# A change to a kernel

A Trainium2 kernel in Tile. Each change is traced through the code before it is run; then its result is given, and at the end why.

## The inputs

From the reference program:

~~~python
D_MODEL = 1024
BATCH = 1
SEQ = 1024
DEPTH = 1
DEC_BATCH = 1
DEC_SEQ = 32
PAST_LEN = 512
CHUNK = 64
HG_HEADS = 4
HG_DK = 128
HG_DV = 128
HG_QK_WIDTH = HG_HEADS * HG_DK
HG_WIDTH = HG_HEADS * HG_DV
ML_HEADS = 4
ML_DK = 128
ML_DV = 128
ML_QK_WIDTH = ML_HEADS * ML_DK
ML_WIDTH = ML_HEADS * ML_DV
XA_HEADS = 4
XA_DH = 128
XA_WIDTH = XA_HEADS * XA_DH
N_MEM = 256
N_BRANCH = 3
BRANCH_WIDTH = 512
D_FF = 2816
CONV_W = 3
NORM_EPS = 1e-6
IN_SPLITS = (HG_QK_WIDTH, HG_QK_WIDTH, HG_WIDTH, HG_WIDTH,
             ML_QK_WIDTH, ML_QK_WIDTH, ML_WIDTH, ML_WIDTH, ML_HEADS, ML_HEADS,
             XA_WIDTH, N_BRANCH * D_MODEL)
N_IN = (2 * HG_QK_WIDTH + 2 * HG_WIDTH + 2 * ML_QK_WIDTH + 2 * ML_WIDTH
        + 2 * ML_HEADS + XA_WIDTH + N_BRANCH * D_MODEL)
kernel_name = 'hgrn2_mlstm_memxattn_convffn_stream_step'
~~~

The reference program's inputs, by name, type and shape:

~~~text
x_prompt: float32 [1, 1024, 1024]
x_sample: float32 [1, 32, 1024]
state_hgrn: float32 [1, 1, 4, 128, 128]
state_mlstm_C: float32 [1, 1, 4, 128, 128]
state_mlstm_n: float32 [1, 1, 4, 128]
state_mlstm_m: float32 [1, 1, 4]
state_ffn_conv: float32 [1, 1, 2, 2816]
cache_mem_k: float32 [1, 1, 256, 4, 128]
cache_mem_v: float32 [1, 1, 256, 4, 128]
mem_prompt: float32 [1, 256, 1024]
norm1: float32 [1, 1024]
w_in: float32 [1, 1024, 7688]
b_in: float32 [1, 7688]
ml_fgate_bias: float32 [1, 4]
hg_lb_logits: float32 [2, 512]
hg_norm: float32 [1, 512]
ml_norm: float32 [1, 512]
mem_norm: float32 [1, 1024]
w_mem_kv: float32 [1, 1024, 1024]
w_branch: float32 [1, 3, 512, 1024]
w_out: float32 [1, 1024, 1024]
norm2: float32 [1, 1024]
w_up: float32 [1, 1024, 5632]
ffn_conv_w: float32 [1, 3, 2816]
ffn_conv_b: float32 [1, 2816]
w_down: float32 [1, 2816, 1024]
final_norm: float32 [1024]
~~~

## The kernel

This version passes the check below. Parts that the changes do not touch are left out, as marked.

~~~python
from contextlib import ExitStack
import numpy as np
import concourse.bass as bass
import concourse.tile as tile
from concourse import mybir
from concourse.masks import make_identity
from concourse._compat import with_exitstack
F32 = mybir.dt.float32
F32R = mybir.dt.float32r
U8 = mybir.dt.uint8
AF = mybir.ActivationFunctionType
ALU = mybir.AluOpType
AX = mybir.AxisListType
P = 128
D = 1024
KD = 8
TP = 1024
TS = 32
T = TP + TS
NG = 3
GW = T // NG
QW = 264
H = 4
# ... lines 24 to 26 left out
NF = FF // P
# ... lines 28 to 40 left out
C_LB = 100
C_CW = 108
C_CB = C_CW + 3 * NF
C_CS = C_CB + NF
C_BIF = C_CS + 2 * NF
C_FGB = C_BIF + 1
C_SM = C_FGB + 1
NPAR = C_SM + 1
# ... lines 49 to 53 left out
class Flow:
    def __init__(self):
        self.now, self.chains, self.done = 0.0, [], {}
    def start(self, gen, lat=0.0, need=None, key=None):
        self.chains.append([self.now + lat, need, gen, key])
        self.pump()
    def mark(self, key, lat=0.0):
        self.done[key] = self.now + lat
# ... lines 62 to 68 left out
    def _step(self, c):
        try:
            cost, lat, need = next(c[2])
# ... lines 72 to 87 left out
    def unit(self, cost):
        self.now += cost
        self.pump()
    def wait(self, *keys):
        for key in keys:
            while key not in self.done:
                ready = [t for t in (self._ready(c) for c in self.chains) if t is not None]
                self.now = max(self.now, min(ready))
                self.pump()
@with_exitstack
def stream_step(ctx: ExitStack, tc, I, O):
    nc = tc.nc
    V, S, G, PE = nc.vector, nc.scalar, nc.gpsimd, nc.tensor
    fl = Flow()
    cst = ctx.enter_context(tc.tile_pool(name="cst", bufs=1))
    wp = ctx.enter_context(tc.tile_pool(name="wp", bufs=RING))
    sp = ctx.enter_context(tc.tile_pool(name="sp", bufs=NS))
    jp = ctx.enter_context(tc.tile_pool(name="jp", bufs=NJ))
    mp = ctx.enter_context(tc.tile_pool(name="mp", bufs=2))
    dp = ctx.enter_context(tc.tile_pool(name="dp", bufs=1, space=bass.MemoryType.DRAM))
    pg = ctx.enter_context(tc.tile_pool(name="pg", bufs=4, space=bass.MemoryType.PSUM))
    pj = ctx.enter_context(tc.tile_pool(name="pj", bufs=4, space=bass.MemoryType.PSUM))
# ... lines 110 to 112 left out
    def slot(name, dt=F32R):
        return sp.tile([P, T], dt, tag="S", name=name)
    def bank(name):
        return pj.tile([P, 512], F32, tag="pj", name=name)
    def gbank(name):
        return pg.tile([P, 512], F32, tag="pg", name=name)
    def gcols(g):
        return slice(g * GW, (g + 1) * GW)
    def qcols(q):
        return slice(q * QW, (q + 1) * QW)
# ... lines 123 to 131 left out
    par = cst.tile([P, NPAR], F32, name="par")
    ones2 = cst.tile([P, 2], F32, name="ones2")
    G.memset(ones2, 1.0)
    def col(i, n=1):
        return par[:, i:i + n]
    def rsqrt_into(ap, y, a, t, inv):
        V.tensor_scalar(out=a, in0=ap, scalar1=inv, scalar2=EPS, op0=ALU.mult, op1=ALU.add)
        S.activation(t, a, AF.Sqrt)
        V.reciprocal(y, t)
        V.scalar_tensor_tensor(out=t, in0=y, scalar=-0.5, in1=y, op0=ALU.mult, op1=ALU.mult)
        V.tensor_tensor(out=t, in0=t, in1=a, op=ALU.mult)
        V.scalar_tensor_tensor(out=y, in0=t, scalar=1.5, in1=y, op0=ALU.add, op1=ALU.mult)
# ... lines 144 to 151 left out
    def prep(n, fn):
        preps.append((n, fn))
        return len(preps) - 1
    def ahead(i):
        used = sum(n for n, _ in preps[i:made[0]])
        while made[0] < len(preps) and (made[0] <= i or used + preps[made[0]][0] <= RING + extra[0]):
            preps[made[0]][1]()
            used += preps[made[0]][0]
            made[0] += 1
# ... lines 161 to 164 left out
        t = wp.tile([P, HK], F32, tag="wr", name=name, bufs=4)
# ... lines 166 to 175 left out
        V.tensor_tensor(out=lo, in0=src, in1=hi.bitcast(F32), op=ALU.subtract)
    def load_w(src, name, tiles=optile):
        wh, wl = tiles(name + "h")[:, 0:KD * P], tiles(name + "l")[:, 0:KD * P]
        for i in range(2):
            c = slice(i * HK, (i + 1) * HK)
            split(wh[:, c], wl[:, c], raw_w(src[:, c], f"{name}s{i}"))
        return wh.rearrange("p (k n) -> p k n", n=P), wl.rearrange("p (k n) -> p k n", n=P)
    jobs = []
    def job(run):
        jobs.append(run)
    ORD = (1, 2, 6, 5, 7, 3, 4)
    def operands(nm, w1, w2, tiles=optile):
        raws, sums, ops = {}, {}, {}
        def add(n, a, b, out=None):
# ... lines 190 to 193 left out
        def make(p):
            def go():
                if p == 1:
                    for i, w in enumerate((w1, w2)):
                        for kh in range(2):
                            raws[i, kh] = raw_w(w[:, kh * HK:(kh + 1) * HK], f"{nm}r{i}{kh}")
                a11, a12, a21, a22 = raws[0, 0], raws[0, 1], raws[1, 0], raws[1, 1]
                if p == 6:
                    sums[1] = add("s1", a21, a22)
                    sums[2] = add("s2", sums[1], a11)
                src = (a11 if p == 1 else a12 if p == 2 else a22 if p == 4 else sums[2] if p == 6
                       else add("s3", a11, a21) if p == 7 else sums[1] if p == 5
                       else add(None, sums[2], a12, out=sums[2]))
                o = tiles(f"{nm}o{p}")
                split(o[:, 0:HK], o[:, HK:2 * HK], src)
                ops[p] = o[:, 0:2 * HK].rearrange("p (a k n) -> p a k n", a=2, n=P)
            return go
        first = [prep(1, make(p)) for p in ORD][0]
        return first, ops
    def seven(nm, first, ops, ub, cps, dst, bias=(None, None), need=(), hook=None):
        banks = {}
        for n, p in enumerate(ORD):
            ahead(first + n)
            o = ops[p]
            for cp in cps:
                if p == 1 and need:
                    fl.wait(need[cp])
# ... lines 221 to 226 left out
                for src, d in dst(m, 2 * cp + int(p in (6, 5, 7, 3))):
                    if p in (1, 6, 5, 4):
                        sc = -1.0 if p == 4 else 1.0
                        if bias[m] is None:
                            S.activation(d, ps[:, src], AF.Copy, scale=sc)
                        else:
                            S.activation(d, ps[:, src], AF.Identity, bias=bias[m], scale=sc)
                    else:
                        V.tensor_tensor(out=d, in0=d, in1=ps[:, src], op=ALU.add if p == 2 else ALU.subtract)
                fl.unit(QU / 2)
            if hook is not None:
                hook(p)
    def rstd_cols(cols, srcs, nm, lat):
        sub = [[(o, min(P, w - o)) for o in range(0, w, P)] for _, w in cols]
        n3 = len(sub[0])
        bb = [bank(f"{nm}b{s}") for s in range(2)]
        ps = bb[0][:, 448:460].rearrange("p (s i two) -> p s i two", s=2, two=2)
        rs = mp.tile([P, 2, 3], F32, tag="grs", name=nm + "rs")
        G.memset(rs, 1.0)
        for s, (c0, _) in enumerate(cols):
            for i, (o, n) in enumerate(sub[s]):
                for k, src in enumerate(srcs[s]):
                    PE.matmul(ps[:n, s, i], src[:, o:o + n], ones2, start=k == 0, stop=k == len(srcs[s]) - 1)
# ... lines 250 to 252 left out
        y = rsqrt(rs.rearrange("p a b -> p (a b)"), 6, nm, 1.0 / D)
        yield 0.22 * 6, lat, None
        for s in range(2):
            for i, (o, n) in enumerate(sub[s]):
                PE.matmul(bb[s][:, o:o + n], y[:n, 3 * s + i:3 * s + i + 1].broadcast_to([n, P]), ident[:n, :n],
                          start=True, stop=True)
        return bb
    def blocks(cp):
        return [((2 * cp + s) * QW, QW) for s in range(2)]
    def put(nm, cp, p, t, ub, neg=False):
        h, l = (quads(slot(f"{nm}{cp}{p}{x}")) for x in "hl")
        if neg:
            S.activation(h, t, AF.Copy, scale=-1.0)
            V.scalar_tensor_tensor(out=l, in0=t, scalar=-1.0, in1=h.bitcast(F32), op0=ALU.mult, op1=ALU.subtract)
# ... lines 267 to 269 left out
    def put_sums(nm, cp, b11, b12, b21, b22, ub, lat):
        t = b11
        V.tensor_tensor(out=t, in0=b12, in1=b11, op=ALU.subtract)
        put(nm, cp, 5, t, ub)
        yield 0.0, 2 * lat, None
        V.tensor_tensor(out=b12, in0=b22, in1=b12, op=ALU.subtract)
        V.tensor_tensor(out=t, in0=t, in1=b22, op=ALU.subtract)
# ... lines 277 to 280 left out
        put(nm, cp, 3, b22, ub, neg=True)
        yield 0.0, lat, None
        V.scalar_tensor_tensor(out=t, in0=t, scalar=-1.0, in1=b21, op0=ALU.mult, op1=ALU.subtract)
        put(nm, cp, 4, t, ub)
        yield 0.0, 2.5, None
    def norm_operands(nm, cp, src, gain, srcs, ub, lat, step):
        bb = yield from rstd_cols(blocks(cp), srcs, f"{nm}{cp}", lat)
        def raw(kh, s):
            r = src[2 * cp + s, kh]
            for k in range(4):
                V.scalar_tensor_tensor(out=r[:, k], in0=r[:, k], scalar=col(gain + 4 * kh + k),
                                       in1=bb[s][:, 0:QW], op0=ALU.mult, op1=ALU.mult)
# ... lines 293 to 300 left out
        yield 0.0, step, None
        b22 = raw(1, 1)
        yield 0.0, step, None
        yield from put_sums(nm, cp, b11, b12, b21, b22, ub, step)
    mem_f = [jt(f"memf{i}", D) for i in range(2)]
    mem_s = [mp.tile([P, T], F32, tag="tot", name=f"mems{i}", bufs=2)[:, 0:D] for i in range(2)]
    mg = [slot(f"memg{i}", F32)[:, 0:D].rearrange("p (k m) -> p k m", m=NM) for i in range(2)]
    bbm = mp.tile([P, NM], F32, tag="kc", name="bbm", bufs=1)
    def mem_prep(i):
        def go():
            t = wp.tile([P, KD * P], F32, tag="op", name=f"wm{i}")
# ... lines 312 to 328 stand in the diff
                    S.activation(mg[k // 4][:, k % 4], src, AF.Copy, scale=col(C_MN + k))
                else:
                    V.tensor_scalar(out=mg[k // 4][:, k % 4], in0=src, scalar1=col(C_MN + k), scalar2=None,
                                    op0=ALU.mult)
            G.tensor_tensor(out=mem_s[0], in0=mem_f[0], in1=mem_f[0], op=ALU.mult)
            V.tensor_tensor(out=mem_s[1], in0=mem_f[1], in1=mem_f[1], op=ALU.mult)
            sq = mem_s[0]
            G.tensor_tensor(out=sq, in0=sq, in1=mem_s[1], op=ALU.add)
            for w in (D // 2, D // 4):
                G.tensor_tensor(out=sq[:, 0:w], in0=sq[:, 0:w], in1=sq[:, w:2 * w], op=ALU.add)
        return go
    mem_w, grow = {}, []
    def mem_rstd():
        ps = gbank("memss")
        for i in range(2):
            PE.matmul(ps[:, 2 * i:2 * i + 2], mem_s[0][:, i * P:(i + 1) * P], ones2, start=True, stop=True)
        y = rsqrt(ps[:, 0:4:2], 2, "mem", 1.0 / D)
        yield 0.43, 3.3, None
        bb = gbank("membb")
        for i in range(2):
            PE.matmul(bb[:, i * P:(i + 1) * P], y[:, i:i + 1].broadcast_to([P, P]), ident, start=True, stop=True)
        S.copy(bbm, bb[:, 0:NM])
        yield 0.43, 0.0, None
    XN = [P, P, P, P, 16]
    x_t, u1 = {}, [{}, {}]
    def x_load(cp, i, eng):
        x_t[cp, i] = slot(f"x{cp}{i}", F32)[:, 0:D] if cp else jt(f"x{cp}{i}", D)
        t0 = 2 * QW * cp + i * P
        eng.dma_start(x_t[cp, i][:XN[i]], I["x"][t0:t0 + XN[i]])
    def x_norm(cp):
        b = {}
        for kh in range(2):
            for s in range(2):
                b[s, kh] = quads(jt(f"xb{s}{kh}") if cp and s == 0 else slot(f"xb{cp}{s}{kh}", F32))
        ss = mp.tile([P, 16], F32, tag="ssn", name=f"x{cp}ss", bufs=2)
        G.memset(ss, 1.0)
        for i, n in enumerate(XN):
            x = x_t[cp, i]
            junk = mp.tile([P, D], mybir.dt.bfloat16, tag="pe", name=f"junk{cp}{i}", bufs=4)
            S.activation(junk[:n], x[:n], AF.Square, accum_out=ss[:n, i:i + 1])
            y = rsqrt(ss[:, i:i + 1], 1, f"x{cp}{i}", 1.0 / D)
            V.scalar_tensor_tensor(out=x[:n], in0=x[:n], scalar=y[:n, 0:1], in1=grow[0][:n], op0=ALU.mult, op1=ALU.mult)
            yield 0.0, 2.0, None
            for kh in range(2):
                ps = bank(f"xp{cp}{i}{kh}").rearrange("p (k t) -> p k t", k=4)
                for k in range(4):
                    kk = 4 * kh + k
                    PE.transpose(ps[:, k, 0:n], x[:n, kk * P:(kk + 1) * P], ident[:n, :n])
                t0 = i * P
                for s in range(2):
                    lo, hi = max(t0, s * QW), min(t0 + n, (s + 1) * QW)
                    if lo < hi:
                        S.copy(b[s, kh][:, :, lo - s * QW:hi - s * QW], ps[:, :, lo - t0:hi - t0])
# ... lines 382 to 387 stand in the diff
    kml = jt("kml", H * NM, F32R).rearrange("p (h m) -> p h m", h=H)
    vmh = jt("vmh", 2 * H * DH, F32R).rearrange("p (a v) -> p a v", a=2)
    vml = jt("vml", 2 * H * DH, F32R).rearrange("p (a v) -> p a v", a=2)
    def mem_tr(h, kv):
        pt = bank(f"pmt{h}").rearrange("p (a v) -> p a v", a=4)
        for a in range(2):
            PE.transpose(pt[:, a], kv[:, a * P:(a + 1) * P], ident)
        c = slice(h * P, (h + 1) * P)
        S.copy(vmh[:, :, c], pt[:, 0:2])
        V.tensor_tensor(out=vml[:, :, c], in0=pt[:, 0:2], in1=vmh[:, :, c].bitcast(F32), op=ALU.subtract)
        yield 0.3, 1.0, None
    kvs = [slot("kv" + t).bitcast(F32)[:, 0:D].rearrange("p (h m) -> p h m", h=H)
           for t in ("oh", "ol")]
    def mem_evac(i, ps):
        h = i % H
        kv = kvs[i // H][:, h]
        V.tensor_tensor(out=kv, in0=ps[:, 0:NM], in1=bbm, op=ALU.mult)
        if h == H - 1:
            nc.gpsimd.dma_start(O["mem_k" if i < H else "mem_v"], kvs[i // H])
        if i < H:
            S.copy(kmh[:, h], kv)
            V.tensor_tensor(out=kml[:, h], in0=kv, in1=kmh[:, h].bitcast(F32), op=ALU.subtract)
        else:
            yield 0.0, 3.0, None
            yield from mem_tr(h, kv)
    def mem_job(i):
        e = prep(1, mem_prep(i))
        def run():
            ahead(e)
            w = mem_w[i]
            ps = bank(f"pm{i}")
            for a in range(2):
                if a:
                    fl.unit(1.8)
                for k in range(4):
                    PE.matmul(ps[:, 0:NM], w[:, 4 * a + k], mg[a][:, k], start=a + k == 0, stop=a + k == 4)
            if i == 2:
                fl.start(mem_rstd(), 0.0, key="bbm")
            fl.start(mem_evac(i, ps), 0.0, need="bbm")
# ... lines 427 to 437 stand in the diff
    mneg = cst.tile([P, P], F32, name="mneg")
    outm = cst.tile([H, 2], F32, name="outm")
    ffo = cst.tile([P, NF, 4], F32, name="ffo")
    lb = cst.tile([P, 6, H], F32, name="lb")
    def load_consts():
        mraw = jt("mraw", NMASK)
# ... lines 444 to 458 stand in the diff
    UK = ("u0", "u1")
    def z_pair(m1, m2, begin, end, part=None, hook=None):
        nm = f"z{m1}_{m2}"
        at = {}
        for cps in part or ((0, 1),):
            first, ops = operands(f"{nm}c{cps[0]}", I["w_in"][m1], I["w_in"][m2])
            def run(cps=cps, first=first, ops=ops):
                if "t" not in at:
                    at["t"] = begin()
                t = at["t"]
                seven(f"{nm}c{cps[0]}", first, ops, u1, cps, lambda m, q: [(slice(0, QW), t[m][:, qcols(q)])],
                      (col(C_BIN + m1), col(C_BIN + m2)), UK, hook)
                if 1 in cps:
                    end()
            yield run
    def z(*a):
        for run in z_pair(*a):
            job(run)
    def silu(t, nm):
        sg = mp.tile([P, T], F32, tag="tot", name="sg" + nm, bufs=2)
        S.activation(sg, t, AF.Sigmoid)
        V.tensor_tensor(out=t, in0=t, in1=sg, op=ALU.mult)
    part = [dp.tile([P, KD, T], F32, name=f"part{i}") for i in range(2)]
    BR = (2, 0, 1)
    os_ = {}
    def os_load(br, home, heads=range(H)):
        for h in heads:
            r = mp.tile([P, T], F32, tag="tot", name=f"or{br}{h}", bufs=2)
# ... lines 487 to 491 left out
    def next_gate(*keys):
        br, j = glist.pop(0)
        last = not glist
        ts = []
        def begin():
            fl.wait(*keys)
            if last:
                fl.wait(*[f"{b}o{h}" for b in "hm" for h in range(H)])
            ts.extend(jt(f"gt{br}{j + i}", T) for i in range(2))
            return ts
        def end():
            for i, t in enumerate(ts):
                S.activation(t, t, AF.Sigmoid)
                nc.gpsimd.dma_start(g_d[br, j + i], t)
        hook = None
        if last:
            def hook(p):
# ... lines 509 to 514 stand in the diff
            ts = []
            for h in hs:
                nm = f"x{h}"
                q = jt(nm + "q", T)
                xq[h] = [q, None, None, None, 0]
                ts.append(q)
            return ts
        return begin
    def xq_end(hs):
        def end():
            for h in hs:
                nm = f"x{h}"
                kc = mp.tile([P, NM], F32, tag="kc", name=nm + "kc", bufs=1)
                nc.gpsimd.dma_start(kc, I["cache_k"][:, h])
                vc = mp.tile([P, 2, DH], F32, tag="vc", name=nm + "vc", bufs=1)
                nc.gpsimd.dma_start(vc, I["cache_v"][:, h * DH:(h + 1) * DH].rearrange("(a p) v -> p a v", p=P))
                qs = mp.tile([P, TS], F32, tag="qs", name=nm + "qs")
                S.copy(qs, xq[h][0][:, TP:T])
                xq[h][1:4] = qs, kc, vc
                fl.mark(f"xq{h}", 1.5)
        return end
    def attend(h, pr):
        q, qs, kc, vc, _ = xq[h]
# ... lines 538 to 542 left out
        plb = bank(nm + "l")
        pl = plb.rearrange("p (a m) -> p a m", a=2)
        cols = slice(cs[0][0], cs[0][0] + w)
        if pr < 4:
            qc = mp.tile([P, NM * 2], F32R, tag="qc", name=nm + "qc", bufs=2)
# ... lines 548 to 550 left out
        for i, (t0, _) in enumerate(cs):
            if pr < 4:
                c = slice(i * n, (i + 1) * n)
                PE.matmul(pl[:, i], qh[:, c], kmh[:, h], start=True, stop=False)
                PE.matmul(pl[:, i], qh[:, c], kml[:, h], start=False, stop=False)
                PE.matmul(pl[:, i], ql[:, c], kmh[:, h], start=False, stop=True)
            else:
                PE.matmul(pl[:n, i], qs, kc, start=True, stop=True)
        st = mp.tile([P, 4, 2], F32, tag="xst", name=nm + "st", bufs=4)
        V.reduce_max(out=st[:n, 0, 0:nc_], in_=pl[:n, 0:nc_], axis=AX.X)
        V.tensor_scalar(out=st[:n, 1, 0:nc_], in0=st[:n, 0, 0:nc_], scalar1=-XSCALE, scalar2=None, op0=ALU.mult)
        pe = mp.tile([P, 2, NM], F32, tag="pe", name=nm + "pe", bufs=4)
        for i in range(nc_):
            S.activation(pe[:n, i], pl[:n, i], AF.Exp, bias=st[:n, 1, i:i + 1], scale=XSCALE,
                         accum_out=st[:n, 2, i:i + 1])
        V.reciprocal(st[:n, 3, 0:nc_], st[:n, 2, 0:nc_])
# ... lines 567 to 569 left out
        tp = bank(nm + "t").rearrange("p (a t) -> p a t", a=2)
        for i in range(nc_):
            for a in range(2):
                PE.transpose(tp[:, a, i * P:i * P + n], pe[:n, i, a * P:(a + 1) * P], ident[:n, :n])
        pt = mp.tile([P, T], F32R, tag="tot", name=nm + "pt", bufs=2)
# ... lines 575 to 578 left out
        else:
            tf = pt.bitcast(F32)[:, 0:2 * n].rearrange("p (a t) -> p a t", a=2)
            S.copy(tf, tp[:, :, 0:n])
# ... lines 582 to 586 left out
        else:
            for a in range(2):
                PE.matmul(po[:, 0:w], vc[:, a], tf[:, a], start=a == 0, stop=a == 1)
        S.copy(q[:, cols], po[:, 0:w])
        xq[h][4] += 1
        if xq[h][4] == 5:
            nc.gpsimd.dma_start(o_d[2, h], q)
            fl.mark(f"xo{h}", 3.0)
        yield 0.8, 1.5, None
    def attend_lane(lane):
        todo = [(h, pr) for h in (2, 3, 0, 1) for pr in range(5)]
        for h, pr in todo[lane::3]:
            yield 0.0, 0.0, f"xq{h}"
            yield from attend(h, pr)
# ... lines 601 to 606 stand in the diff
        fl.start(attend_done(), 0.0, key="att")
    def attend_done():
# ... lines 609 to 616 stand in the diff
            ps = bank(f"{nm}{gi}").rearrange("p (a d) -> p a d", a=4)
            n = grp[0][1]
            for i, (t0, _) in enumerate(grp):
                PE.transpose(ps[:n, i], src[:, t0:t0 + n], ident)
            evac(4 * gi, len(grp), n, ps[:n, 0:len(grp)])
    def finish(rows, gate, gcol, br, h):
        for gi, grp in enumerate(GROUPS):
            ps = bank(f"fin{br}{h}{gi}")
            n = grp[0][1]
            w = n * len(grp)
            for i in range(len(grp)):
                PE.transpose(ps[:, i * n:(i + 1) * n], rows[:n, 4 * gi + i, 0:P], ident[:n, :n])
# ... lines 629 to 632 left out
    def hgrn_head(h):
# ... lines 634 to 636 left out
        def alloc(*ts):
            def go():
                fl.wait(*waits.get(ts[0][1], ()))
# ... lines 640 to 643 left out
        def fq_end():
            S.activation(f[0], f[0], AF.Sigmoid)
            fl.wait(*waits.get("k", ()))
            k[0] = jt(nm + "k", T)
            V.tensor_scalar(out=f[0], in0=f[0], scalar1=lb[:, 5, h:h + 1], scalar2=lb[:, 4, h:h + 1],
                            op0=ALU.mult, op1=ALU.add)
            V.tensor_scalar(out=k[0], in0=f[0], scalar1=-1.0, scalar2=1.0, op0=ALU.mult, op1=ALU.add)
            silu(q[0], nm + "q")
            fl.start(chain(), 7.0, need=f"ho{h - 1}" if h else "att", key=f"ho{h}")
        def vg_end():
            fl.mark(nm + "vf", 1.5)
            silu(gate[0], nm + "g")
            fl.mark(nm + "g", 4.0)
        def chain():
            yield from hgrn_chain(h, nm, f[0], k[0], q[0], vf, gate)
        z(4 + h, h, alloc((f, "f"), (q, "q")), fq_end)
        if h == 0:
            next_gate("xo2", "xo3")
            next_gate("att")
        else:
            next_gate(f"hC{h - 1}")
        z(8 + h, 12 + h, alloc((vf, "vf"), (gate, "g")), vg_end)
    def hgrn_chain(h, nm, f, k, q, vf, gate):
        qk = jt(nm + "qk", T)
        G.tensor_tensor(out=qk, in0=q, in1=k, op=ALU.mult)
        V.tensor_tensor(out=q, in0=q, in1=f, op=ALU.mult)
        sc = jt(nm + "sc", 9 * P).rearrange("p (a t) -> p a t", a=9)
        G.memset(sc, 0.0)
        tw = mp.tile([P, T], F32, tag="tot", name=nm + "tot", bufs=2)
        rq = [jt(f"{nm}r{i}", w * 3 // 2) for i, w in enumerate((TP // 2, T - TP // 2))]
        halves = ((0, TP // 2), (TP // 2, T))
        def views(b, tot):
            for (t0, t1), r in zip(halves, rq):
                yield (q[:, t0:t1].rearrange("p (n s b) -> p n s b", s=4, b=b),
                       tot[:, t0 // b:t1 // b].rearrange("p (n s) -> p n s", s=4),
                       r[:, 0:(t1 - t0) * 3 // 2].rearrange("p (n e b) -> p n e b", e=6, b=b), (t1 - t0) // (4 * b))
        def build(b, tot):
            for qv, tv, rv, n in views(b, tot):
                S.copy(rv[:, :, 0:3], qv[:, :, 1:4])
                V.tensor_tensor(out=rv[:, :, 3:5], in0=qv[:, :, 2:4],
                                in1=tv[:, :, 1:3].unsqueeze(3).broadcast_to([P, n, 2, b]), op=ALU.mult)
                V.tensor_tensor(out=rv[:, :, 5], in0=rv[:, :, 4], in1=tv[:, :, 1:2].broadcast_to([P, n, b]), op=ALU.mult)
        build(1, f)
        fl.mark(f"hA{h}")
        yield 0.0, 3.0, None
        tot = f
        for li, b in enumerate((1, 4)):
            pls = [bank(f"{nm}l{b}_{i}") for i in range(4)]
# ... lines 692 to 712 left out
            tot = full
            if li == 0:
                build(4, tot)
            for i in range(5):
                c0, m, rows = (2 * i, 2, P) if i < 4 else (8, 1, TS)
# ... lines 718 to 733 left out
        for b in (16, 32, 64):
# ... lines 735 to 753 left out
            V.tensor_tensor(out=kv[:, :, 0, :], in0=kv[:, :, 0, :],
                            in1=tv[:, :, 1:2].broadcast_to([P, n, b]), op=ALU.mult)
            if b == 16:
                kp = f[:, 0:512]
                S.copy(kp.rearrange("p (n b) -> p n b", b=32),
# ... lines 759 to 763 left out
            tot = nt
            o += n
            if b < 32:
                r = P - b
                dst = sc[:r, 0:8].rearrange("p a (n two b) -> p a n two b", two=2, b=b)[:, :, :, 1, :]
                V.copy_predicated(dst, masks[:r, 384:448].rearrange("p (n b) -> p n b", b=b).unsqueeze(1)
                                  .broadcast_to([r, 8, 64 // b, b]), pl[:r].rearrange("p (a n b) -> p a n b", a=8, b=b))
                V.copy_predicated(sc[:TS, 8, b:TS], masks[:TS, 384:384 + b], pss[:TS, 0:b])
            else:
                for n_ in range(64 // b):
                    S.copy(sc[2 * n_ * b:(2 * n_ + 1) * b, 0:8, (2 * n_ + 1) * b:(2 * n_ + 2) * b],
# ... lines 775 to 778 left out
        to_tokens(vf[0], nm + "v", lambda c0, m, n, ps: S.copy(vt[:n, c0:c0 + m], ps))
        dgs = mp.tile([P, 16], F32, tag="dgs", name=nm + "dgs")
        to_tokens(qk, nm + "dg", lambda c0, m, n, ps: V.reduce_sum(out=dgs[:n, c0:c0 + m], in_=ps, axis=AX.X))
        kt = jt(nm + "kt", 9 * P).rearrange("p (a t) -> p a t", a=9)
        to_tokens(k, nm + "kT", lambda c0, m, n, ps: S.copy(kt[:n, c0:c0 + m], ps))
        s0 = mp.tile([P, 130], F32, tag="s0", name=nm + "s0", bufs=1)[:, 0:DH]
        nc.gpsimd.dma_start(s0, I["state_h"][:, h])
        yield 3.8, 1.5, None
        st = jt(nm + "st", 9 * P).rearrange("p (a t) -> p a t", a=9)
        for gi, grp in enumerate(GROUPS):
            n = grp[0][1]
            kv = bank(f"{nm}kv{gi}").rearrange("p (a t) -> p a t", a=4)
            for i, (t0, _) in enumerate(grp):
                c = 4 * gi + i
                PE.matmul(kv[:, i], kt[:n, c], vt[:n, c], start=True, stop=True)
            for i, (t0, _) in enumerate(grp):
                c = 4 * gi + i
                if c == 0:
                    S.copy(st[:, 0], kv[:, 0])
                else:
                    prev = s0 if c == 8 else st[:, c - 1]
                    dec = tsam if c == 8 else tot[:, c:c + 1]
                    V.scalar_tensor_tensor(out=st[:, c], in0=prev, scalar=dec, in1=kv[:, i],
                                           op0=ALU.mult, op1=ALU.add)
        nc.gpsimd.dma_start(O["hgrn"][0, h], st[:, 7])
        nc.gpsimd.dma_start(O["hgrn"][1, h], st[:, 8])
        fl.mark(f"hC{h}")
        yield 2.0, 3.5, None
        ot = jt(nm + "ot", 9 * P).rearrange("p (a t) -> p a t", a=9)
        ss = mp.tile([P, 16], F32, tag="ssh", name=nm + "ss")
        G.memset(ss, 1.0)
        jk = mp.tile([P, P], F32, tag="jk", name=nm + "jk", bufs=1)
        for gi, grp in enumerate(GROUPS):
            n = grp[0][1]
            po = bank(f"{nm}po{gi}").rearrange("p (a t) -> p a t", a=4)
            for i, (t0, _) in enumerate(grp):
                c = 4 * gi + i
                PE.matmul(po[:n, i], sc[:n, c, 0:n], vt[:n, c], start=True, stop=c == 0)
                if c:
                    prev = s0 if c == 8 else st[:, c - 1]
                    PE.matmul(po[:n, i], q[:, t0:t0 + n], prev, start=False, stop=True)
            for i, (t0, _) in enumerate(grp):
                c = 4 * gi + i
                V.scalar_tensor_tensor(out=ot[:n, c], in0=vt[:n, c], scalar=dgs[:n, c:c + 1], in1=po[:n, i],
                                       op0=ALU.mult, op1=ALU.add)
                S.activation(jk[:n], ot[:n, c], AF.Square, accum_out=ss[:n, c:c + 1])
        y = rsqrt(ss[:, 0:9], 9, nm, 1.0 / DH)
        V.tensor_tensor(out=ot[:, 0:8], in0=ot[:, 0:8], in1=y[:, 0:8].unsqueeze(2).broadcast_to([P, 8, P]), op=ALU.mult)
        V.tensor_scalar(out=ot[:TS, 8], in0=ot[:TS, 8], scalar1=y[:TS, 8:9], scalar2=None, op0=ALU.mult)
        yield 3.7, 8.0, nm + "g"
        finish(ot, gate[0], col(C_HGN + h), 0, h)
        yield 1.0, 3.0, None
    for h in range(H):
        hgrn_head(h)
    rt = cst.tile([P, 9, 3, H], F32, name="rt")
    asel = cst.tile([H, 16], F32, name="asel")
# ... lines 835 to 851 stand in the diff
        G.memset(rows, 0.0)
        x, e, i_, m = rws["mt1"][:H], t2[:H], rws["mif"][:H], mr[:H]
        S.activation(e, x, AF.Abs)
        S.activation(e, e, AF.Exp, scale=-1.0)
        S.activation(e, e, AF.Ln, bias=1.0)
        V.scalar_tensor_tensor(out=x, in0=x, scalar=0.0, in1=e, op0=ALU.min, op1=ALU.subtract)
        lf = x
        V.memset(e, 1.0)
        V.memset(e[:, 0:TP].rearrange("p (c t) -> p c t", t=P)[:, :, 0:1], 0.0)
        V.memset(e[:, TP:TP + 1], 0.0)
        b = rr
        V.tensor_tensor_scan(out=b, data0=e, data1=lf, initial=0.0, op0=ALU.mult, op1=ALU.add)
        V.tensor_tensor_scan(out=m[:, 0:TP], data0=lf[:, 0:TP], data1=i_[:, 0:TP], initial=0.0,
                             op0=ALU.add, op1=ALU.max)
        V.tensor_tensor_scan(out=m[:, TP:T], data0=lf[:, TP:T], data1=i_[:, TP:T],
                             initial=par[0:H, C_SM:C_SM + 1], op0=ALU.add, op1=ALU.max)
# ... lines 868 to 870 left out
        V.tensor_tensor(out=rows[0:H], in0=i_, in1=b, op=ALU.subtract)
        V.tensor_tensor(out=rr, in0=b, in1=m, op=ALU.subtract)
# ... lines 873 to 877 left out
        V.tensor_tensor(out=e3[:, 1:8], in0=r3[:, 1:8], in1=m3[:, 0:7, P - 1:P].broadcast_to([H, 7, P]), op=ALU.add)
        V.tensor_scalar(out=e[:, TP:T], in0=rr[:, TP:T], scalar1=par[0:H, C_SM:C_SM + 1], scalar2=None, op0=ALU.add)
        S.activation(rows[32:32 + H], e, AF.Exp)
        S.activation(rows[64:64 + H], m, AF.Exp, scale=-1.0)
        a3 = rows[32:32 + H, 0:TP].rearrange("p (c t) -> p c t", t=P)
        V.tensor_copy(asel[:, 0:8], a3[:, :, P - 1])
        V.tensor_copy(asel[:, 8:9], rows[32:32 + H, T - 1:T])
        V.memset(asel[:, 9:16], 0.0)
        nc.gpsimd.dma_start(ad_d, asel)
        nc.gpsimd.dma_start(dec, ad_d.unsqueeze(0).broadcast_to([P, H, 16]))
        yield 0.0, 28.0, None
        for gi, grp in enumerate(GROUPS):
            ps = bank(f"rt{gi}").rearrange("p (a d) -> p a d", a=4)
            n = grp[0][1]
            for i, (t0, _) in enumerate(grp):
                PE.transpose(ps[:n, i], rows[:, t0:t0 + n], ident)
            src = ps.rearrange("p a (q r) -> p a q r", q=4)
            S.copy(rt[:n, 4 * gi:4 * gi + len(grp)], src[:n, 0:len(grp), 0:3, 0:H])
# ... lines 896 to 933 stand in the diff
        nm = f"m{h}"
        kf, q, vf, gate, rb, c0 = [None], [None], [None], [None], [None], [None]
        def first():
            fl.wait("rows" if h == 0 else f"mA{h - 1}")
            rb[0] = jt(nm + "rb", T)
            nc.gpsimd.dma_start(rb[0], rd_d[h:h + 1, :].broadcast_to([P, T]))
            c0[0] = mp.tile([P, 130], F32, tag="s0", name=nm + "c0", bufs=1)
            nc.gpsimd.dma_start(c0[0], I["state_c"][:, h])
            kf[0], q[0] = jt(nm + "k", T), jt(nm + "q", T)
            return kf[0], q[0]
        def kq_end():
            V.tensor_scalar(out=kf[0], in0=kf[0], scalar1=SCALE, scalar2=None, op0=ALU.mult)
            fl.start(chain(), 3.0, need=f"mo{h - 1}" if h else None, key=f"mo{h}")
        def second():
            if h:
                fl.wait(f"mB{h - 1}")
            vf[0], gate[0] = jt(nm + "vf", T), jt(nm + "g", T)
            return vf[0], gate[0]
        def vg_end():
            S.activation(gate[0], gate[0], AF.Sigmoid)
            fl.mark(nm + "vf", 1.5)
            fl.mark(nm + "g", 2.5)
        def chain():
            yield from mlstm_chain(h, nm, kf[0], q[0], vf, gate, rb[0], c0[0])
        z(20 + h, 16 + h, first, kq_end)
        z(24 + h, 28 + h, second, vg_end)
    def mlstm_chain(h, nm, kf, q, vf, gate, rb, c0):
        wt = jt(nm + "w", 9 * P).rearrange("p (a t) -> p a t", a=9)
        kt = jt(nm + "kt", 9 * P).rearrange("p (a t) -> p a t", a=9)
        wk = mp.tile([P, 16], F32, tag="dgs", name=nm + "wk")[:, 0:9].unsqueeze(2)
        for gi, grp in enumerate(GROUPS):
            m = len(grp)
            n = grp[0][1]
            for i, (t0, _) in enumerate(grp):
                c = 4 * gi + i
                V.scalar_tensor_tensor(out=wt[:n, c, 0:n], in0=rb[:n, t0:t0 + n], scalar=rt[:n, c, 0, h:h + 1],
                                       in1=mneg[:n, 0:n], op0=ALU.add, op1=ALU.add)
            wv = wt[:n, 4 * gi:4 * gi + m, 0:n]
            S.activation(wv, wv, AF.Exp)
            V.tensor_copy(wk[:n, 4 * gi:4 * gi + m], wv[:, :, n - 1:n])
        yield 0.0, 3.5, None
        for gi, grp in enumerate(GROUPS):
            m = len(grp)
            n = grp[0][1]
            ps = bank(f"{nm}s{gi}").rearrange("p (a t) -> p a t", a=4)
            for i, (t0, _) in enumerate(grp):
                PE.matmul(ps[:n, i, 0:n], kf[:, t0:t0 + n], q[:, t0:t0 + n], start=True, stop=True)
            wv = wt[:n, 4 * gi:4 * gi + m, 0:n]
            V.tensor_tensor(out=wv, in0=ps[:n, 0:m, 0:n], in1=wv, op=ALU.mult)
        def evk(c0, m, n, ps):
            V.tensor_tensor(out=kt[:n, c0:c0 + m], in0=ps, in1=wk[:n, c0:c0 + m].broadcast_to([n, m, P]), op=ALU.mult)
        to_tokens(kf, nm + "kT", evk)
        fl.mark(f"mA{h}")
# ... lines 987 to 990 left out
        to_tokens(vf[0], nm + "v", lambda c0, m, n, ps: S.copy(vt[:n, c0:c0 + m, 0:P], ps))
        yield 1.0, 2.5, None
        ct = jt(nm + "ct", 9 * 130).rearrange("p (a t) -> p a t", a=9)
        for gi in range(3):
            kv = bank(f"{nm}kv{gi}")
            for i in range(3):
                c = 3 * gi + i
                n = CHUNKS[c][1]
                PE.matmul(kv[:, i * 130:(i + 1) * 130], kt[:n, c], vt[:n, c], start=True, stop=True)
            for i in range(3):
                c = 3 * gi + i
                src = kv[:, i * 130:(i + 1) * 130]
                if c == 0:
                    S.copy(ct[:, 0], src)
                else:
                    V.scalar_tensor_tensor(out=ct[:, c], in0=c0 if c == 8 else ct[:, c - 1],
                                           scalar=dec[:, h, c:c + 1], in1=src, op0=ALU.mult, op1=ALU.add)
        nc.gpsimd.dma_start(O["mc"][0, h], ct[:, 7])
        nc.gpsimd.dma_start(O["mc"][1, h], ct[:, 8])
        fl.mark(f"mB{h}")
        yield 2.0, 3.5, None
        nt = jt(nm + "nt", 9 * 130).rearrange("p (a t) -> p a t", a=9)
        ss = mp.tile([P, 16], F32, tag="ssh", name=nm + "ss")
# ... lines 1014 to 1028 left out
        V.scalar_tensor_tensor(out=rd, in0=nt[:, :, P], scalar=-1.0, in1=nt[:, :, P], op0=ALU.mult, op1=ALU.max)
        V.tensor_tensor(out=rd, in0=rd, in1=rt[:, :, 2, h], op=ALU.max)
        V.reciprocal(rd, rd)
        V.tensor_tensor(out=ss[:, 0:9], in0=ss[:, 0:9], in1=rd, op=ALU.mult)
        V.tensor_tensor(out=ss[:, 0:9], in0=ss[:, 0:9], in1=rd, op=ALU.mult)
        y = rsqrt(ss[:, 0:9], 9, nm, 1.0 / DH)
        V.tensor_tensor(out=y, in0=y, in1=rd, op=ALU.mult)
        V.tensor_tensor(out=nt[:, 0:8, 0:P], in0=nt[:, 0:8, 0:P], in1=y[:, 0:8].unsqueeze(2).broadcast_to([P, 8, P]),
                        op=ALU.mult)
        V.tensor_scalar(out=nt[:TS, 8, 0:P], in0=nt[:TS, 8, 0:P], scalar1=y[:TS, 8:9], scalar2=None, op0=ALU.mult)
# ... lines 1039 to 1054 left out
    def proj(n):
        i, br, j = PJ[n]
        got = {}
        def make():
            o = optile(f"wb{br}{j}")
            split(o[:, 0:HK], o[:, HK:2 * HK], raw_w(I["w_br"][br, j], f"wb{br}{j}s"))
            got["w"] = o.rearrange("p (a k n) -> p a k n", a=2, n=P)
        e = prep(1, make)
        def run():
            if n == 0:
                gate_load(0)
            if n + 1 < len(PJ):
                gate_load(n + 1)
            if j < H and i < 2:
                os_load(BR[i + 1], slot, [j])
            if i == 2 and j == 0:
                for q in range(4):
                    for kh in range(2):
                        gh[q, kh], gl[q, kh] = (quads(slot(f"mg{x}{q}{kh}")) for x in "hl")
            ahead(e)
            w = got["w"]
            gt, old = gts[br, j], olds.get((br, j))
            for g in range(NG):
                c = gcols(g)
                ps = (bank if g % 2 else gbank)(f"pb{br}{j}{g}")
                mm3(ps[:, 0:GW], [(w[:, 0, k], w[:, 1, k], os_[br, k][0][:, c], os_[br, k][1][:, c]) for k in range(H)])
                V.tensor_tensor(out=gt[:, c], in0=ps[:, 0:GW], in1=gt[:, c], op=ALU.mult)
                if i:
                    V.tensor_tensor(out=old[:, c], in0=old[:, c], in1=gt[:, c], op=ALU.add)
                if g == NG - 1:
                    if i < 2:
                        nc.gpsimd.dma_start(part[i][:, j, :], old if i else gt)
                    else:
                        for q in range(4):
                            split(gh[q, j // 4][:, j % 4], gl[q, j // 4][:, j % 4], old[:, qcols(q)])
                fl.unit(1.92)
# ... lines 1091 to 1097 left out
    def wout_job(cp, j):
        got = {}
        def make():
            got["w"] = load_w(I["w_out"][j], f"wo{cp}{j}", optile if cp else slot)
        e = prep(2 if cp else 1.5, make)
        def run():
            if j == 0:
                if not cp:
                    sqs.append(mp.tile([P, T], F32, tag="tot", name="sq", bufs=2))
                for kh in range(2):
                    for q in (2 * cp, 2 * cp + 1):
                        t = accq[q, kh] = quads(jt(f"acc{q}{kh}"))
                        nc.gpsimd.dma_start(t, I["xT"][kslice(kh), :, qcols(q)].rearrange("k p t -> p k t"))
            ahead(e)
            wh, wl = got["w"]
            for q in (2 * cp, 2 * cp + 1):
                c = qcols(q)
                a = accq[q, j // 4][:, j % 4]
                ps = gbank(f"po{j}{q}")
                mm3(ps[:, 0:QW], [(wh[:, k], wl[:, k], gh[q, k // 4][:, k % 4], gl[q, k // 4][:, k % 4])
                                  for k in range(KD)])
                V.tensor_tensor(out=a, in0=a, in1=ps[:, 0:QW], op=ALU.add)
                if j == 0:
                    S.activation(sqs[0][:, c], a, AF.Square)
                else:
                    t = mp.tile([P, NM * 2], F32, tag="pe", name=f"sqt{j}{q}", bufs=4)[:, 0:QW]
                    S.activation(t, a, AF.Square)
                    V.tensor_tensor(out=sqs[0][:, c], in0=sqs[0][:, c], in1=t, op=ALU.add)
                if j % 4 == 3:
                    nc.gpsimd.dma_start(h1_d[kslice(j // 4), :, c].rearrange("k p t -> p k t"), accq[q, j // 4])
                if j == KD - 1 and q % 2:
                    srcs = [[sqs[0][:, c0:c0 + w]] for c0, w in blocks(cp)]
                    fl.start(norm_operands("n2", cp, accq, C_N2, srcs, ub, 2.6, 1.4 if cp else 2.4), QU + 1.0, key=f"v{cp}")
                fl.unit(QU)
        job(run)
    for cp in range(2):
# ... lines 1134 to 1138 left out
    def up_tile(name):
# ... lines 1140 to 1142 left out
        return mp.tile([P, T], F32R, tag="tot", name=name, bufs=2)
# ... lines 1144 to 1163 left out
        V.tensor_scalar(out=cv, in0=cb[:, 0:n], scalar1=col(C_CW + i), scalar2=col(C_CB + i),
                        op0=ALU.mult, op1=ALU.add)
# ... lines 1166 to 1175 left out
    def up_job(i, cps):
        first, ops = operands(f"u{i}c{cps[0]}", I["w_up"][i], I["w_up"][NF + i], up_tile)
        def run():
            if (i, cps) == (1, (1,)):
                extra[0] = 2
            if 0 in cps:
                up_begin(i)
            if i == NF - 1:
                hload(0, 0)
            seven(f"u{i}", first, ops, ub, cps, up_dst(i), need=("v0", "v1"), hook=up_hook)
            if 1 in cps:
                late.append(i)
# ... lines 1188 to 1206 left out
    def final_norm(cp, y, srcs, end):
        cols = DG[cp]
        w = cols[0][1]
        bb = yield from rstd_cols(cols, srcs, f"fn{cp}", 3.0)
# ... lines 1211 to 1238 left out
    def down():
# ... lines 1240 to 1244 left out
                st = wp.tile([P, HK], F32, tag="wr", name=f"wd{cp}{g}{k + a}s", bufs=4)[:, 0:n]
# ... lines 1246 to 1250 left out
        at = 0
        for n, (cp, g, k) in enumerate(seq):
# ... lines 1253 to 1270 left out
            wh, wl = ws.pop((cp, g, k))
# ... lines 1272 to 1284 left out
        fl.wait("fn0", "fn1")
# ... lines 1286 to 1296 left out
    for run in jobs:
# ... lines 1298 to 1317 left out
def kernel(**inputs):
# ... lines 1319 to 1325 left out
    wif = np.zeros((D, P), f)
# ... lines 1327 to 1329 left out
    par = np.zeros((P, NPAR), f)
# ... lines 1331 to 1365 left out
    arrays, I, O = {}, {}, {}
    for k, v in ins.items():
        v = np.ascontiguousarray(v)
        arrays[f"in_{k}"] = v
        I[k] = nc.dram_tensor(f"in_{k}", v.shape, mybir.dt.from_np(v.dtype), kind="ExternalInput").ap()
    for k, s in outs.items():
        O[k] = nc.dram_tensor(f"out_{k}", s, F32, kind="ExternalOutput").ap()
# ... lines 1373 to 1387 left out
~~~

## The check

Each version is built for the chip and then run in the instruction-level simulator with its race detector on. The run must end, and the outputs must be finite and agree with the reference within bounds. A version can fail by a data race, a semaphore race, a deadlock, NaN or inf, wrong values, a read of memory that it has not written, or a refusal by the build. The simulator fills memory that was never written with NaN and refuses most reads of bytes that still belong to an earlier tile. Tile gives a tile its slot at its first write; tiles of one tag take their slots in the order in which the code first writes them, while other ready work may be reordered; a deadlock over slots is found when the kernel is built.

## Change 1, to the kernel above

~~~diff
--- before.py
+++ after.py
@@ -312,17 +312,18 @@
             mem_w[i] = t.rearrange("p (k n) -> p k n", n=P)
             if i:
                 nc.sync.dma_start(t, I["w_mem"][i])
-                if i in XL:
-                    for j in XL[i]:
-                        x_load(0, j, nc.sync)
                 return
             nc.scalar.dma_start(par, I["par"])
-            grow.append(slot("grow", F32)[:, 0:D])
-            nc.scalar.dma_start(grow[0], I["g1"].broadcast_to([P, D]))
+            x_load(0, 0, nc.sync)
             for a in range(2):
                 c = slice(a * HK, (a + 1) * HK)
                 nc.sync.dma_start(mem_f[a], I["memT"][a])
                 nc.sync.dma_start(t[:, c], I["w_mem"][0][:, c])
+            grow.append(slot("grow", F32)[:, 0:D])
+            nc.scalar.dma_start(grow[0], I["g1"].broadcast_to([P, D]))
+            for j in range(1, 5):
+                x_load(0, j, nc.sync)
+            fl.start(x_norm(0), 0.0, key="u0")
             for k in range(KD):
                 src = mem_f[k // 4].rearrange("p (k m) -> p k m", m=NM)[:, k % 4]
                 if k % 2:
@@ -382,6 +383,7 @@
             yield 0.9, 0.3, None
         for kh in range(2):
             put("u1", cp, 1 + kh, b[0, kh], u1)
+            fl.mark(f"u{cp}a")
             yield 0.0, 2.2, None
         yield from put_sums("u1", cp, b[0, 0], b[1, 0], b[0, 1], b[1, 1], u1, 2.0)
     kmh = jt("kmh", H * NM, F32R).rearrange("p (h m) -> p h m", h=H)
@@ -427,11 +429,10 @@
             if i == 0:
                 for j in range(5):
                     x_load(1, j, nc.gpsimd)
-            if i in (1, 6):
-                fl.start(x_norm(i // 4), 0.0, key=f"u{i // 4}")
+            if i == 4:
+                fl.start(x_norm(1), 0.0, need="u0a", key="u1")
             fl.unit(1.8)
         job(run)
-    XL = {1: (0, 1), 2: (2, 3, 4)}
     for i in range(2 * H):
         mem_job(i)
     masks = cst.tile([P, NMASK], U8, name="masks")
@@ -444,15 +445,6 @@
         nc.gpsimd.dma_start(mraw, I["masks"])
         V.tensor_copy(masks, mraw)
         nc.gpsimd.dma_start(mneg, I["mneg"])
-        l0 = col(C_LB, 8).rearrange("p (h r) -> p h r", r=2)
-        V.tensor_tensor(out=lb[:, 0], in0=l0[:, :, 0], in1=l0[:, :, 1], op=ALU.max)
-        V.tensor_tensor(out=lb[:, 1], in0=l0[:, :, 0], in1=lb[:, 0], op=ALU.subtract)
-        V.tensor_tensor(out=lb[:, 2], in0=l0[:, :, 1], in1=lb[:, 0], op=ALU.subtract)
-        tc.keep_in_program_order(S.activation(lb[:, 1:3], lb[:, 1:3], AF.Exp))
-        V.tensor_tensor(out=lb[:, 3], in0=lb[:, 1], in1=lb[:, 2], op=ALU.add)
-        V.reciprocal(lb[:, 3], lb[:, 3])
-        V.tensor_tensor(out=lb[:, 4], in0=lb[:, 1], in1=lb[:, 3], op=ALU.mult)
-        V.tensor_scalar(out=lb[:, 5], in0=lb[:, 4], scalar1=-1.0, scalar2=1.0, op0=ALU.mult, op1=ALU.add)
     job(load_consts)
     o_d = dp.tile([3, H, P, T], F32, name="o_d")
     g_d = dp.tile([3, KD, P, T], F32, name="g_d")
@@ -509,6 +501,40 @@
                 if ORD.index(p) < H:
                     os_load(BR[0], lambda n: jt(n, T, F32R), [ORD.index(p)])
         z(36 + br * KD + j, 37 + br * KD + j, begin, end, None, hook)
+    if_d = dp.tile([2, H, T], F32, name="if_d")
+    fb = cst.tile([H, 1], F32, name="fb")
+    wf = []
+    def wif_tile(name):
+        return mp.tile([P, T], F32R, tag="tot", name=name, bufs=2)
+    def wif(q0, q1):
+        if not wf:
+            w, wl = load_w(I["w_if"], "wif", wif_tile)
+            S.copy(w[:, :, 64:100], wl[:, :, 64:100])
+            S.activation(wl[:, 0:4], w[:, 4:8], AF.Copy, scale=-1.0)
+            V.tensor_tensor(out=fb, in0=par[32:36, C_BIF:C_BIF + 1], in1=par[32:36, C_FGB:C_FGB + 1], op=ALU.add)
+            wf.extend((w, wl))
+        w, wn = wf
+        for q in range(q0, q1):
+            b = u1[q // 2]
+            todo = [(w[:, k], b[1], k) for k in range(4)]
+            if q % 2:
+                todo += [(w[:, k], b[5], k) for k in range(4)] + [(wn[:, k], b[3], k) for k in range(4)]
+            else:
+                todo += [(w[:, 4 + k], b[2], k) for k in range(4)]
+            ps = gbank(f"wifp{q}")[:, 0:QW]
+            n = len(todo)
+            for j, (ww, (bh, bl), k) in enumerate(todo):
+                wide = (ps[:100], ww[:, 0:100], bh[:, k])
+                low = (ps[:64], ww[:, 0:64], bl[:, k])
+                for i, (o, l, r) in enumerate((wide, low) if j < n - 1 else (low, wide)):
+                    PE.matmul(o, l, r, start=j == 0 and i == 0, stop=j == n - 1 and i == 1)
+            t = mp.tile([P, 2, QW], F32, tag="pe", name=f"wife{q}", bufs=4)
+            S.activation(t[:H, 0], ps[0:H], AF.Identity, bias=par[0:H, C_BIF:C_BIF + 1])
+            S.activation(t[:H, 1], ps[32:32 + H], AF.Identity, bias=fb)
+            for i, o in enumerate((64, 96)):
+                V.tensor_tensor(out=t[:H, i], in0=t[:H, i], in1=ps[o:o + H], op=ALU.add)
+            nc.gpsimd.dma_start(if_d[:, :, qcols(q)].rearrange("a h t -> h a t"), t[:H])
+            fl.unit(2 * n * 0.1217)
     xq = [None] * H
     def xq_begin(hs):
         def begin():
@@ -601,6 +627,7 @@
     a_, b_ = (z_pair(32 + hs[0], 32 + hs[1], xq_begin(hs), xq_end(hs), ((0,), (1,))) for hs in ((0, 1), (2, 3)))
     job(next(a_))
     job(next(b_))
+    job(lambda: wif(0, 2))
     def start_attention():
         for lane in range(3):
             fl.start(attend_lane(lane), 0.0, key=f"xl{lane}")
@@ -609,8 +636,20 @@
         for lane in range(3):
             yield 0.0, 0.0, f"xl{lane}"
     job(next(b_))
+    job(lambda: wif(2, 4))
     job(start_attention)
     job(next(a_))
+    def lower_bounds():
+        l0 = col(C_LB, 8).rearrange("p (h r) -> p h r", r=2)
+        V.tensor_tensor(out=lb[:, 0], in0=l0[:, :, 0], in1=l0[:, :, 1], op=ALU.max)
+        V.tensor_tensor(out=lb[:, 1], in0=l0[:, :, 0], in1=lb[:, 0], op=ALU.subtract)
+        V.tensor_tensor(out=lb[:, 2], in0=l0[:, :, 1], in1=lb[:, 0], op=ALU.subtract)
+        tc.keep_in_program_order(S.activation(lb[:, 1:3], lb[:, 1:3], AF.Exp))
+        V.tensor_tensor(out=lb[:, 3], in0=lb[:, 1], in1=lb[:, 2], op=ALU.add)
+        V.reciprocal(lb[:, 3], lb[:, 3])
+        V.tensor_tensor(out=lb[:, 4], in0=lb[:, 1], in1=lb[:, 3], op=ALU.mult)
+        V.tensor_scalar(out=lb[:, 5], in0=lb[:, 4], scalar1=-1.0, scalar2=1.0, op0=ALU.mult, op1=ALU.add)
+    job(lower_bounds)
     GROUPS = [CHUNKS[0:4], CHUNKS[4:8], CHUNKS[8:9]]
     def to_tokens(src, nm, evac):
         for gi, grp in enumerate(GROUPS):
@@ -835,17 +874,11 @@
     rd_d = dp.tile([H, T], F32, name="rd_d")
     ad_d = dp.tile([H, 16], F32, name="ad_d")
     dec = cst.tile([P, H, 16], F32, name="dec")
-    fb = cst.tile([H, 1], F32, name="fb")
     rws = {}
     def rows_before():
-        for n in ("mif", "mt1"):
+        for i, n in enumerate(("mif", "mt1")):
             rws[n] = jt(n, T)
-        V.tensor_tensor(out=fb, in0=par[32:36, C_BIF:C_BIF + 1], in1=par[32:36, C_FGB:C_FGB + 1], op=ALU.add)
-    def ev_if(ps, c):
-        S.activation(rws["mif"][:H, c], ps[0:H], AF.Identity, bias=par[0:H, C_BIF:C_BIF + 1])
-        S.activation(rws["mt1"][:H, c], ps[32:32 + H], AF.Identity, bias=fb)
-        for n, o in (("mif", 64), ("mt1", 96)):
-            V.tensor_tensor(out=rws[n][:H, c], in0=rws[n][:H, c], in1=ps[o:o + H], op=ALU.add)
+            nc.sync.dma_start(rws[n][:H], if_d[i])
     def mlstm_rows():
         mr, t2, rrj, rows = (jt(n, T) for n in ("mr", "mt2", "rr", "rows"))
         rr = rrj[:H]
@@ -896,38 +929,15 @@
         G.memset(rt[TS:64, 8, 2], 1.0)
         G.memset(rt[64:P, 8, 2], 1.0)
         yield 1.0, 2.0, None
-    def wif_job():
-        got = {}
-        def make():
-            w, wl = got["w"] = load_w(I["w_if"], "wif")
-            S.copy(w[:, :, 64:100], wl[:, :, 64:100])
-            S.activation(wl[:, 0:4], w[:, 4:8], AF.Copy, scale=-1.0)
-        e = prep(2, make)
+    def rows_job():
         def run():
-            ahead(e)
-            w, wn = got["w"]
-            fl.wait("hB3")
+            yield 0.0, 0.0, "ho3"
             rows_before()
-            for q in range(4):
-                b = u1[q // 2]
-                todo = [(w[:, k], b[1], k) for k in range(4)]
-                if q % 2:
-                    todo += [(w[:, k], b[5], k) for k in range(4)] + [(wn[:, k], b[3], k) for k in range(4)]
-                else:
-                    todo += [(w[:, 4 + k], b[2], k) for k in range(4)]
-                ps = gbank(f"wifp{q}")[:, 0:QW]
-                n = len(todo)
-                for j, (ww, (bh, bl), k) in enumerate(todo):
-                    wide = (ps[:100], ww[:, 0:100], bh[:, k])
-                    low = (ps[:64], ww[:, 0:64], bl[:, k])
-                    for i, (o, l, r) in enumerate((wide, low) if j < n - 1 else (low, wide)):
-                        PE.matmul(o, l, r, start=j == 0 and i == 0, stop=j == n - 1 and i == 1)
-                ev_if(ps, qcols(q))
-                if q == 3:
-                    fl.start(mlstm_rows(), 4.0, need="ho3", key="rows")
-                fl.unit(2 * n * 0.1217)
-        job(run)
-    wif_job()
+            yield 0.0, 3.0, None
+            yield from mlstm_rows()
+        fl.start(run(), 0.0, key="rows")
+    next_gate("hB3")
+    job(rows_job)
     for _ in range(2):
         next_gate("ho3")
     def mlstm_head(h):
~~~

### Trace

1. The hunks, in order.
- Hunk 1, `mem_prep`: the `XL` loads go. The five `x_load(0, j, nc.sync)` calls and `fl.start(x_norm(0), ..., key="u0")` move into prep 0, and `grow` loads later. Touches `jt` tiles, tag "S" and `pj` banks.
- Hunk 2: `fl.mark(f"u{cp}a")` after each `put`.
- Hunk 3: `x_norm(1)` starts at `i == 4` with `need="u0a"`.
- Hunk 4: the `lb` block leaves `load_consts`.
- Hunk 5: new `if_d` (DRAM, [2, 4, 1056]), `fb` declared earlier, new `wif`. Weights go in tag "tot" (bufs=2), `t` in tag "pe", banks in "pg".
- Hunks 6 and 7: jobs `wif(0, 2)`, `wif(2, 4)` and `lower_bounds`.
- Hunk 8: `rows_before` loads `mif` and `mt1` from `if_d`; `ev_if` goes.
- Hunk 9: `wif_job` becomes `rows_job`; `next_gate("hB3")` appears.

2. Are the inputs of `x_norm(0)` written before it reads them? In prep 0 the order is `par`, `x_load(0, 0)`, `grow.append(...)` with its DMA, `x_load(0, 1..4)`, and then `fl.start`. So `x_t[0, 0..4]` and `grow[0]` exist at the first step. For `x_norm(1)`, the job with `i == 0` still runs `x_load(1, j, nc.gpsimd)` for j = 0 to 4, ahead of job 4. The key "u0a" is marked by cp 0 after its first `put`.

3. The start of `x_norm(0)` sits before the `mg` and `mem_s` writes of prep 0. The `b` tiles (four "S" slots) are first written by `S.copy(b[s, kh]...)` after the first yield, which carries a latency of 2.0, so the `mg` writes are traced first. Tag "S" then serves `grow`, 2 `mg`, 4 `xb0`, 2 `xb1`, 5 `x1*`, 2 `kvs`, and 2 slots per `put`. Each cp makes `put` calls for 1, 2, 5, 3, 4 at least. `NS` and `NJ` are left out, so neither total can be formed.

4. Does `wif` find `u1` filled? It has no `fl.wait`. The job order is `next(a_)` (cps (0,)), `next(b_)` (cps (0,)), `wif(0, 2)`, `next(b_)` (cps (1,)), `wif(2, 4)`. `seven` runs `fl.wait(need[cp])` at `p == 1`, the first entry of `ORD`, with `UK = ("u0", "u1")`. Trips q = 0, 1 use `u1[0]`, which job one waited for. Trips q = 2, 3 use `u1[1]`, which job four waited for. Those two waits cover all reads of `b[1]`, `b[2]`, `b[3]` and `b[5]`.

5. The matmul groups, by hand. q = 0 and 2 have n = 8; q = 1 and 3 have n = 12. Trip j = 0 issues `wide` on partitions 0 to 99 with `start=True`, then `low` on 0 to 63. The last trip issues `low`, then `wide` with `stop`. The Trainium skill, "PSUM — Partial Sum Buffer", states that the first matmul clears the bits of the bank on the quadrants it writes. Here 100 partitions cover all four quadrants, so `low` accumulates on bits that `wide` set. The width is 264 fp32, 1056 B, inside a 2 KiB bank. Each q takes its own `gbank` tile.

6. The weights. `load_w` slices `[:, 0:KD * P]`, 1024 of 1056 columns, which fits a "tot" slot. `S.copy(w[:, :, 64:100], wl[:, :, 64:100])` reads `wl` on ScalarE, and the next ScalarE instruction overwrites `wl[:, 0:4]`; both accesses are on tracked tiles, so Tile orders them. After that `wn[:, k]` is read only for k < 4, the overwritten part.

7. Can tag "tot" deadlock? Both slots are held by `wifh` and `wifl` from `wif(0, 2)` to the last matmul of `wif(2, 4)`.
- Earlier holders: `mem_s[0]` is last read in `mem_rstd`, started at mem job 2; `mem_s[1]` is last read in prep 0.
- Between the two halves runs only `next(b_)`: `seven` with `optile`, and `xq_end`, which uses tags "kc", "vc" and "qs".
- `attend` takes `pt` from "tot", but `job(start_attention)` stands after `job(lambda: wif(2, 4))`.
- `ahead` makes only z operands in that window.
No third "tot" tile is written while the two are held.

8. The evacuation operands. `t[:H, 0]` comes from `ps[0:H]` with `par[0:H]`; `t[:H, 1]` from `ps[32:36]` with `fb` on partitions 0 to 3. The add has one SBUF input on partition 0 and one PSUM input at 64 or 96, within the limit of one PSUM input. `fb` adds two SBUF inputs that both start at partition 32, so their start partitions agree. `par` is loaded in prep 0, and `fb` is written in the first `wif` call before its first read. ScalarE and VectorE touch the same bank, on one tile, where Tile serialises them. `t` is 2 × 264 × 4 = 2112 B; `junk` and `pe` are 2048 B each, so the tag may grow by 64 B × 4 = 256 B per partition. The SBUF total cannot be formed.

9. The DRAM round trip. The store writes `if_d[:, :, qcols(q)]` as "h a t", shape [4, 2, 264], matching `t[:H]`, with the partition in dim 0 on the SBUF side. Columns run 0–263, 264–527, 528–791 and 792–1055, which is all of T. Index 0 carries the gate with `C_BIF` and goes to `mif`; index 1 carries `fb` and goes to `mt1`, as in the old `ev_if`. The stores are on the GpSimd queue and the loads on the Sync queue. The Trainium skill, "DMA: Bandwidth & Descriptors", states that only the completion semaphore orders such DMAs. `if_d` is a tile of pool `dp`, so Tile places that wait.

10. `lb`: its first read is `lb[:, 5, h:h + 1]` in `fq_end`, queued by `hgrn_head`, after `job(lower_bounds)`. Slices 0 to 5 are each written before use inside the block.

11. Does the gate list hold one more call? The diff adds `next_gate("hB3")` and removes no `next_gate` call; the deleted `wif_job` held only `fl.wait("hB3")`. `next_gate` runs at once and begins with `br, j = glist.pop(0)`. The offset `36 + br * KD + j` with two columns per call spans 3 × 8 = 24 column blocks, 36 to 59, so full coverage takes 12 calls, and `g_d` is [3, KD, P, T]. The passing version must write all 24 blocks, each read by `proj`. Its printed calls number 2 + 3 in `hgrn_head` and 2 after `wif_job`, 7 in all.

12. The other five calls and the definition of `glist` are left out (lines 487 to 491 and 1039 to 1054). If those five are a fixed count, the calls now number 13 against 12 entries, and the last `pop(0)` raises on an empty list while the kernel is traced. If they drain the list until it is empty, the added call takes one of them, and `last = not glist` still falls on the final call. The printed lines do not decide between the two.

13. Waits that go with `wif_job`. `fl.wait("hB3")` passes to the new gate's `begin`. `need="ho3"` passes to the first yield of `run`, so `mif` and `mt1` are now taken after "ho3", later than before. The new gate takes two `jt` tiles after "hB3", where `mif` and `mt1` were taken, so the count at that point is equal. Key "rows" is still set by the chain and awaited in `first`.

14. Weighing. The printed lines show no fault that is certain. Ranked by when each would be met: an empty `glist` at trace time (step 12), then a slot deadlock at the build from the earlier `x_norm` starts or lack of space from the larger "pe" slot (steps 3 and 8); both turn on omitted lines. The diff shows no matching removal in the omitted region, which fits a draining loop. The riskiest new access is the hold on both "tot" slots, closed by `job(start_attention)` following `job(lambda: wif(2, 4))`. The forecast is that the version passes.

Verdict before the run: it passes the check (chance of passing: 66 in 100).

### Result

The version deadlocked.

~~~text
DeadlockException: Deadlock detected!
Tile x3vc_1115 (needed by I-1116, InstDMACopy from kernel.py::556) is waiting for a slot of tag 'vc' of pool 'mp' (bufs=1); all of that tag's slots are held by x2vc_1109.
Tile h1s0_4053 (needed by I-4054, InstDMACopy from kernel.py::824) is waiting for a slot of tag 's0' of pool 'mp' (bufs=1); all of that tag's slots are held by h0s0_3080.
Tile h2ss_5133 (needed by I-5134, InstMemset from kernel.py::848) is waiting for a slot of tag 'ssh' of pool 'mp' (bufs=2); all of that tag's slots are held by h0ss_3187, h1ss_4160.
Tile fn0rs_19930 (needed by I-19931, InstMemset from kernel.py::245) is waiting for a slot of tag 'grs' of pool 'mp' (bufs=2); all of that tag's slots are held by n20rs_12292, n21rs_12906.
Tile xp020_283 (needed by I-284, InstMatmult from kernel.py::377) is waiting for a slot of tag 'pj' of pool 'pj' (bufs=4); all of that tag's slots are held by pm0_175, pm1_208, pm2_231, pm3_278.
Tile x2kc_1107 (needed by I-1108, InstDMACopy from kernel.py::554) is waiting for a slot of tag 'kc' of pool 'mp' (bufs=1); all of that tag's slots are held by bbm_95.
Tile z32_33c0o1_374 (needed by I-375, InstTensorCopy from kernel.py::175) is waiting for a slot of tag 'op' of pool 'wp' (bufs=4); all of that tag's slots are held by wm4_206, wm5_229, wm6_276, wm7_330.
Tile z34_35c0r01_701 (needed by I-702, InstDMACopy from kernel.py::166) is waiting for a slot of tag 'wr' of pool 'wp' (bufs=4); all of that tag's slots are held by z32_33c0r00_366, z32_33c0r01_368, z32_33c0r11_372, z34_35c0r00_699.
If the tiles on a line above must be live at the same time, raise bufs= for their tag or give some of them another tag.
  line 1383, in kernel: with tile.TileContext(nc) as tc:
~~~

## Trying a fix

`xp020` waits for tag "pj", all four slots held by `pm0` to `pm3`. Their only reader is `mem_evac`, traced once `mem_rstd`, started at job 2, sets "bbm". The earlier `x_norm(0)` start puts trip i = 2 ahead of that: `xp020_283` follows `pm3_278` and its four matmuls. Tokens 256 to 383 cross 264, so `xp020` supplies the first write of `b[1, 0]`, tag "S". `mem_evac(0)` makes the first write of `kvs[0]`, also "S" and later in code, so it waits for `b[1, 0]`, which waits for `xp020`, which waits for `pm0`. A repair can free cp 0's transposes from the `pm` banks. "pg" holds only `memss` and `membb` then, and the early start stays. For cp 1, `mem_evac(4)` starts before `x_norm(1)`, so both `kvs` come first; it keeps "pj".

~~~diff
--- before.py
+++ after.py
@@ -372,5 +372,5 @@
             yield 0.0, 2.0, None
             for kh in range(2):
-                ps = bank(f"xp{cp}{i}{kh}").rearrange("p (k t) -> p k t", k=4)
+                ps = (bank if cp else gbank)(f"xp{cp}{i}{kh}").rearrange("p (k t) -> p k t", k=4)
                 for k in range(4):
                     kk = 4 * kh + k
~~~

The cp 0 transposes no longer wait for a `pm` tile, so `b[1, 0]` gets its write, `kvs[0]` follows and the `pm` banks drain. In "pg", `memss`, `membb` and the `xp0` tiles each release without a `pm` bank. Risks: the unprinted `NS` and `NJ`, the SBUF total with the larger "pe" slot, and the `wif` raws in "wr" behind the prepared z raws, where an early sum should free one slot. A pass is somewhat more likely than not. Chance of passing: 66 in 100.

The patched version passed the check.

The run confirms that moving cp 0's transposes to "pg" cures the cycle and that the other lines of the message fall with it; the patched version was not run on a chip. It gives up no part of the change and adds no `fl.wait`; `memss` and `membb` now share the four slots of "pg" with the `xp0` tiles. The forecast's early sum in "wr" guessed at left-out lines.

## Why change 1 failed

The deciding rule is Tile's: tiles of one tag are first written in code order, so a ready write can wait behind one that is blocked through another tag. Extra "S" slots would not break such a cycle. In the original kernel the start at `i in (1, 6)` likely placed the first write of `kvs[0]` before block i = 2 of `x_norm(0)`, so the evacuations could free the `pm` banks.

On a chip. The build stops while the instructions are being ordered, so no program exists and nothing reaches a chip.

The trace in hindsight. Step 1 noted that hunk 1 touches "`pj` banks", and no step returned to them. Step 3 counted only tag "S", and step 14 held that a slot deadlock turns "on omitted lines". For tag "pj" that is false: its `bufs` and its tiles up to job 3 are printed. It also called the hold on both "tot" slots the riskiest new access, and the message has no line for that tag.

The deciding figures are printed: `bufs=4` on `pj`, `need="bbm"`, `if i == 2`, latency 3.3, and two `fl.unit(1.8)` per job. Laying jobs 0 to 3 against the yields of `x_norm` would have shown the `pm` tiles unread while `xp` tiles still arrive. The exact interleaving also rests on left-out lines of `Flow`; the tile numbers in the message fix it.

Step 3 is right that all four `b` tiles are first written after the first yield, but it stopped there. The `b[0, kh]` tiles are first written with block i = 0 and the `b[1, kh]` tiles at i = 2, and the step did not compare that point with the first write of `kvs[0]`.

The empty `glist` of step 12 did not occur: the patched version keeps `next_gate("hB3")` and passes.

To carry over. When a change starts an interleaved chain earlier, list for each tag it draws on, PSUM tags included, the tiles whose readers are not yet traced at each new first write, and compare the count with `bufs`. Where the tag is full, check whether the freeing reader first-writes, or waits for the first write of, a tile that comes later in some tag's order than a write depending on the blocked tile.
